# A change to a kernel

A Trainium2 kernel in Tile. Each change is traced through the code before it is run; then its result is given, and at the end why.

## The inputs

From the reference program:

~~~python
D_MODEL = 1024
BATCH = 1
SEQ = 2048
DEPTH = 1
HEAD_DIM = 64
D_ATTN = D_MODEL // 2
D_RWKV = D_MODEL - D_ATTN
N_Q_HEADS = D_ATTN // HEAD_DIM
N_KV_HEADS = max(1, N_Q_HEADS // 4)
Q_PER_KV = N_Q_HEADS // N_KV_HEADS
D_KV = N_KV_HEADS * HEAD_DIM
WINDOW = 128
BLOCK = 128
N_BUCKETS = 32
MAX_DISTANCE = 128
N_RWKV_HEADS = D_RWKV // HEAD_DIM
LORA_DECAY = 64
LORA_ICLR = 64
LORA_GATE = 128
RWKV_COLS = 3 * D_RWKV + LORA_DECAY + LORA_ICLR + LORA_GATE
RWKV_SPLITS = (D_RWKV, 2 * D_RWKV, 3 * D_RWKV, 3 * D_RWKV + LORA_DECAY, 3 * D_RWKV + LORA_DECAY + LORA_ICLR)
D_IN = D_ATTN + 2 * D_KV + RWKV_COLS
D_FF = 4 * D_MODEL
CONV_WIDTH = 3
NORM_EPS = 1e-6
GN_EPS = 64e-5
NEG_INF = -1e30
kernel_name = "hymba_swa_sink_rwkv7_convffn_sandwich"
_drawn_inputs = setup_inputs
def setup_inputs(seed: int = 0) -> dict:
    key = jax.random.key(seed)
    ks = jax.random.split(key, 24)
    L = DEPTH
    nrm = lambda k, shape, s: jax.random.normal(k, shape, jnp.float32) * s
    return {
        "x": jax.random.normal(ks[0], (BATCH, SEQ, D_MODEL), jnp.float32),
        "norm_mix_pre": 1.0 + nrm(ks[1], (L, D_MODEL), 0.02),
        "norm_mix_post": 1.0 + nrm(ks[2], (L, D_MODEL), 0.02),
        "norm_ffn_pre": 1.0 + nrm(ks[3], (L, D_MODEL), 0.02),
        "norm_ffn_post": 1.0 + nrm(ks[4], (L, D_MODEL), 0.02),
        "w_in": nrm(ks[5], (L, D_MODEL, D_IN), D_MODEL ** -0.5),
        "rel_bias": nrm(ks[6], (N_BUCKETS, N_Q_HEADS), 0.5),
        "sinks": nrm(ks[7], (L, N_Q_HEADS), 0.5),
        "rwkv_shift_mix": jax.random.uniform(ks[8], (L, RWKV_COLS), jnp.float32),
        "w0": jax.random.uniform(ks[9], (L, D_RWKV), jnp.float32, -5.0, 0.0),
        "w_decay_up": nrm(ks[10], (L, LORA_DECAY, D_RWKV), 0.5 * LORA_DECAY ** -0.5),
        "a0": nrm(ks[11], (L, D_RWKV), 0.1),
        "w_iclr_up": nrm(ks[12], (L, LORA_ICLR, D_RWKV), 0.5 * LORA_ICLR ** -0.5),
        "w_gate_up": nrm(ks[13], (L, LORA_GATE, D_RWKV), LORA_GATE ** -0.5),
        "k_k": 0.85 + nrm(ks[14], (L, D_RWKV), 0.05),
        "k_a": 1.0 + nrm(ks[15], (L, D_RWKV), 0.05),
        "r_k": nrm(ks[16], (L, N_RWKV_HEADS, HEAD_DIM), 0.1),
        "ln_x_g": 1.0 + nrm(ks[17], (L, D_RWKV), 0.02),
        "ln_x_b": nrm(ks[18], (L, D_RWKV), 0.02),
        "w_out": nrm(ks[19], (L, D_MODEL, D_MODEL), D_MODEL ** -0.5),
        "w_ffn_up": nrm(ks[20], (L, D_MODEL, 2 * D_FF), D_MODEL ** -0.5),
        "conv_w": nrm(ks[21], (L, CONV_WIDTH, 2 * D_FF), CONV_WIDTH ** -0.5),
        "conv_b": nrm(ks[22], (L, 2 * D_FF), 0.02),
        "w_ffn_down": nrm(ks[23], (L, D_FF, D_MODEL), D_FF ** -0.5),
    }
def setup_inputs(seed=0):
    import zlib
    import numpy as np
    out = dict(_drawn_inputs(seed))
    spreads = {}
    factors = {'norm_mix_post': 3.38,
     'norm_ffn_pre': 3.603,
     'norm_ffn_post': 17.528,
     'sinks': 43.048,
     'ln_x_g': 3.685,
     'ln_x_b': 3.771,
     'conv_b': 3.479}
    for name, (base, spread) in spreads.items():
        noise = np.random.default_rng([zlib.crc32(name.encode()), seed]).standard_normal(out[name].shape)
        drawn = base * np.exp(spread * noise) if base else spread * noise
        out[name] = __import__('jax').numpy.asarray(drawn.astype(out[name].dtype))
    for name, factor in factors.items():
        out[name] = (out[name] * factor).astype(out[name].dtype)
    return out
~~~

## The kernel

This version passes the check below. Parts that the changes do not touch are left out, as marked.

~~~python
import math
from contextlib import ExitStack
import concourse.bass as bass
import concourse.tile as tile
from concourse import mybir
from concourse.masks import make_identity
from concourse._compat import with_exitstack
F32 = mybir.dt.float32
F32R = mybir.dt.float32r
AF = mybir.ActivationFunctionType
ALU = mybir.AluOpType
AX = mybir.AxisListType
PSUM = bass.MemoryType.PSUM
P = 128
D = 1024
SEQ = 2048
FF = 4096
EPS = 1e-6
GN_EPS = 64e-5
C = 64
H = 8
def mm3(nc, out, terms, first=True, last=True):
    n = len(terms)
    for i, (l, r) in enumerate(terms):
        for j, (a, b) in enumerate(((l[0], r[0]), (l[0], r[1]), (l[1], r[0]))):
            nc.tensor.matmul(out=out, lhsT=a, rhs=b, start=first and i == 0 and j == 0,
                             stop=last and i == n - 1 and j == 2)
def bcast_rows(ap, n=P):
    return bass.AP(tensor=ap.tensor, offset=ap.offset, ap=[[0, n]] + [list(a) for a in ap.ap[1:]])
def split(nc, hi, lo, raw):
    nc.scalar.copy(out=hi, in_=raw)
    nc.vector.tensor_tensor(out=lo, in0=raw, in1=hi, op=ALU.subtract)
def rstd(nc, pool, ss, scale, eps, mhalf, tag):
    n = ss.shape[1]
    v = pool.tile([P, n], F32, tag=tag + "v", name=tag + "v")
    nc.gpsimd.tensor_scalar(out=v, in0=ss, scalar1=scale, scalar2=eps, op0=ALU.mult, op1=ALU.add)
    r = pool.tile([P, n], F32, tag=tag + "r", name=tag + "r")
    nc.gpsimd.tensor_tensor(out=r, in0=v, in1=mhalf[:, :n], op=ALU.pow)
    return r
def bias_lines(nc, pool, psum, rel_bias, onehot, neg, line_d):
# ... lines 41 to 44 left out
    ln = pool("ln")[:H, :384]
    nc.sync.dma_start(out=ln, in_=bcast_rows(neg, H))
    pl = psum("pl")[:H, :384]
    nc.tensor.matmul(out=pl, lhsT=rb, rhs=oh, start=True, stop=True)
    nc.vector.tensor_tensor(out=ln, in0=pl, in1=ln, op=ALU.add)
    nc.sync.dma_start(out=line_d, in_=ln[:, None, :].to_broadcast([H, P, 384]))
def hsum(nc, pool, tag, h2t, hq, k):
    t = pool.tile([P, 2, 2, 512], F32, tag=tag, name="hs")
    nc.sync.dma_start(out=t, in_=h2t.rearrange("(a k) p (b n) -> p k a b n", a=2, b=2)[:, k])
    sub = nc.gpsimd.tensor_tensor
    sub(out=t[:, 0, 0], in0=t[:, 0, 1], in1=t[:, 0, 0], op=ALU.subtract)
    sub(out=t[:, 0, 1], in0=t[:, 1, 1], in1=t[:, 0, 1], op=ALU.subtract)
    sub(out=t[:, 1, 1], in0=t[:, 1, 1], in1=t[:, 0, 0], op=ALU.subtract)
    sub(out=t[:, 1, 0], in0=t[:, 1, 0], in1=t[:, 1, 1], op=ALU.subtract)
    nc.sync.dma_start(out=hq.rearrange("a b p k n -> p k a b n")[:, k], in_=t)
def conv_consts(nc, cw, pt, conv_w, conv_b, rows, ident):
    nc.sync.dma_start(out=rows[:, 0, :], in_=conv_w[0:2, :].rearrange("w (j p) -> (w j) p", p=P))
    nc.sync.dma_start(out=rows[0:64, 1, :], in_=conv_w[2, :].rearrange("(j p) -> j p", p=P))
    nc.sync.dma_start(out=rows[64:128, 1, :], in_=conv_b.rearrange("(j p) -> j p", p=P))
# ... lines 64 to 72 stand in the diff
    with ExitStack() as es:
        rp = es.enter_context(tc.tile_pool(name="dr", bufs=2))
        def places(st, ids, side):
            bps.update({i: st.enter_context(tc.tile_pool(name=f"d{i}", bufs=1, side=side)) for i in ids})
        bps = {}
        places(es, (0, 1), "left")
        ep = es.enter_context(tc.tile_pool(name="de", bufs=1, side="right"))
        places(es, range(4, 14), "right")
        pss = [es.enter_context(tc.tile_pool(name=f"dp{i}", bufs=1, space=PSUM)) for i in range(8)]
# ... lines 82 to 154 stand in the diff
            def hsrc(half, j):
                b = h2t[half].rearrange("(a k) p (b n) -> a b p k n", a=2, b=2)
                q = hq[half]
                return (b[0, 0], b[1, 0], q[1, 1], q[0, 0], b[1, 1], q[0, 1], q[1, 0])[j]
            raws, wops, hops = {}, {}, {}
            def hload(half, j):
                t = rp.tile([P, 4, 512], F32, name="hr")
                nc.sync.dma_start(out=t, in_=hsrc(half, j))
                raws["h", half, j] = t
            def hprep(half, j):
                hi, lo = big(2 * j, "hh"), big(2 * j + 1, "hl")
                r = raws.pop(("h", half, j))
                n = HPIECE if half == 0 else 4
                for k in range(0, 4, n):
                    split(nc, hi[:, k:k + n], lo[:, k:k + n], r[:, k:k + n])
                hops[half, j] = hi, lo
            def wload(n):
                t = rp.tile([P, 4, 512], F32, name="wr")
                for b in range(2):
                    col = b * NU + n % NU
# ... lines 175 to 177 left out
            def wprep(n, j):
                r = raws[n]
                t = r[0]
                tt = nc.gpsimd.tensor_tensor
                if j == 0:
                    src = t[:, 0]
                    for i in range(2):
                        r.append(wp.tile([P, 512], F32, name="s", bufs=3))
                    tt(out=r[1], in0=t[:, 2], in1=t[:, 3], op=ALU.add)
                    tt(out=r[2], in0=r[1], in1=t[:, 0], op=ALU.subtract)
                elif j == 1:
                    src = t[:, 1]
                elif j == 2:
                    src = r[2]
                    tt(out=t[:, 2], in0=t[:, 0], in1=t[:, 2], op=ALU.subtract)
                elif j == 3:
                    src = r[1]
                    tt(out=t[:, 1], in0=t[:, 1], in1=r[2], op=ALU.subtract)
                else:
                    src = t[:, j - 3]
                hi = wp.tile([P, 4, P], F32R, name="wh")
# ... lines 199 to 210 stand in the diff
                nc.vector.tensor_copy(out=u[:, 0:2], in_=halo[:, col, :])
                us_[n, b] = u
                return u
            def conv(n, b):
                col = b * NU + n % NU
# ... lines 216 to 253 stand in the diff
            slots += [pos[k] for k in sorted(pos)]
            wload(0)
            wload(1)
            for j in range(7):
                hload(0, j)
                if j < LEAD:
                    wprep(*slots[j])
                hprep(0, j)
            for p, (n, j) in enumerate(slots):
                if p + LEAD < len(slots):
                    m, i = slots[p + LEAD]
                    wprep(m, i)
                    if i == 6 and m + 2 < N:
                        wload(m + 2)
                product(n, j)
                post(n, j)
                if n < 4 and j == 6:
                    hsum(nc, rp, "hr", h2t[1], hq[1], n)
                if n == NU - 2 and j == 2:
# ... lines 273 to 359 stand in the diff
    SB = 512
    NT = SB // P
    NC = SB // C
    with ExitStack() as es:
        xp = es.enter_context(tc.tile_pool(name="ax", bufs=2))
        cp = es.enter_context(tc.tile_pool(name="ac", bufs=1))
        hp_ = es.enter_context(tc.tile_pool(name="ah", bufs=1))
        wp = es.enter_context(tc.tile_pool(name="aw", bufs=2))
        ep = es.enter_context(tc.tile_pool(name="ae", bufs=1))
        ps_l = es.enter_context(tc.tile_pool(name="apl", bufs=2, space=PSUM))
        ps_s = es.enter_context(tc.tile_pool(name="aps", bufs=1, space=PSUM))
        ps_m = es.enter_context(tc.tile_pool(name="apm", bufs=1, space=PSUM))
        ps_p = es.enter_context(tc.tile_pool(name="app", bufs=2, space=PSUM))
        ps_x = es.enter_context(tc.tile_pool(name="apx", bufs=2, space=PSUM))
        NE = 6
        def E(name, tag="e", bufs=NE, dtype=F32):
            return ep.tile([P, SB], dtype, tag=tag, name=name, bufs=bufs)
        xv = x.rearrange("(t p) d -> t p d", p=P)
        wv = w_in.rearrange("(k p) f -> p k f", p=P)
        first = [ep.tile([P, D], F32, tag=t, name="x0") for t in ("md", "mp", "w", "tf")]
        gpre = cp.tile([P, D], F32, name="gpre")
        for tt, t in enumerate(first):
# ... lines 382 to 385 left out
        def load_x(sb):
            raw = hp_.tile([P, 8, SB], F32, name="hr")
            hrs[sb] = raw
            for tt in range(NT):
                if sb == 0:
                    xt = first[tt]
                else:
                    xt = xp.tile([P, D], F32, name="xt")
                    nc.sync.dma_start(out=xt, in_=xv[sb * NT + tt])
                junk = xp.tile([P, D], F32, name="junk", bufs=1)
                ss = xp.tile([P, 1], F32, name="ss")
                nc.scalar.activation(out=junk, in_=xt, func=AF.Square, accum_out=ss)
                rs = rstd(nc, xp, ss, 1.0 / D, EPS, mhalf, "an")
                nc.vector.scalar_tensor_tensor(out=xt, in0=xt, scalar=rs, in1=gpre, op0=ALU.mult, op1=ALU.mult)
                for q in range(2):
                    pt = ps_x.tile([P, 4, P], F32, name="hx")
                    for k in range(4):
                        nc.tensor.transpose(out=pt[:, k, :], in_=xt[:, (q * 4 + k) * P:(q * 4 + k + 1) * P], identity=ident)
                    nc.any.tensor_copy(out=raw[:, q * 4:q * 4 + 4, tt * P:(tt + 1) * P], in_=pt)
                yield
        for _ in load_x(0):
# ... lines 407 to 419 left out
        half = cp.tile([P, 12], F32, name="half")
        nc.vector.tensor_scalar(out=half[:, 0:8], in0=vec[:, 0:8], scalar1=0.5, scalar2=None, op0=ALU.mult)
        nc.vector.tensor_scalar(out=half[:, 8:12], in0=k_a, scalar1=0.5, scalar2=None, op0=ALU.mult)
        hw0, ha0, hka = half[:, 0:4], half[:, 4:8], half[:, 8:12]
        omix = cp.tile([P, 14], F32, name="omix")
        nc.vector.tensor_scalar(out=omix, in0=mix, scalar1=-1.0, scalar2=1.0, op0=ALU.mult, op1=ALU.add)
        wl2, wup = [], []
        for h, w in ((0, w_decay), (1, w_iclr)):
            raw = ep.tile([P, 512], F32, tag="e", name="wraw", bufs=NE)
            nc.sync.dma_start(out=raw[0:64], in_=w)
            nc.sync.dma_start(out=raw[64:128], in_=w)
            hi = cp.tile([P, 512], F32R, name=f"wup{h}")
            nc.scalar.copy(out=hi, in_=raw)
            lo = cp.tile([P, 512], F32R, name=f"wlo{h}")
            nc.vector.tensor_tensor(out=lo, in0=raw, in1=hi, op=ALU.subtract)
            wl2.append(lo)
            wup.append(hi)
        raw = ep.tile([P, 512], F32, tag="e", name="wraw", bufs=NE)
        nc.sync.dma_start(out=raw, in_=w_gate)
        wgh = cp.tile([P, 512], F32R, name="wgh")
        wgl = cp.tile([P, 512], F32R, name="wgl")
        split(nc, wgh, wgl, raw)
# ... lines 442 to 452 left out
        reset = cp.tile([P, SB], F32, name="reset")
# ... lines 454 to 457 left out
        halo = cp.tile([P, 14], F32, name="halo")
        nc.vector.memset(halo, 0.0)
        def segment(sb, nxt):
            t0 = sb * SB
            h = []
            for k in range(8):
                hi = hp_.tile([P, SB], F32R, name="hh", bufs=8)
                lo = hp_.tile([P, SB], F32R, name="hl", bufs=8)
                split(nc, hi, lo, hrs[sb][:, k, :])
                h.append((hi, lo))
            def proj(cols):
                raw = wp.tile([P, 8, P], F32, name="wr")
                w = P // len(cols)
                for i, c in enumerate(cols):
                    nc.sync.dma_start(out=raw[:, :, i * w:(i + 1) * w], in_=wv[:, :, c:c + w])
                hi = wp.tile([P, 8, P], F32R, name="wh")
                lo = wp.tile([P, 8, P], F32R, name="wl")
                split(nc, hi, lo, raw)
                u = ps_p.tile([P, SB], F32, name="pj")
                mm3(nc, u, [((hi[:, k, :], lo[:, k, :]), h[k]) for k in range(8)])
                return u
            def shifted(i, tag="sh", bufs=5):
                u = proj([768 + i * P])
                s = ep.tile([P, SB + 1], F32, name="ps", tag="ps", bufs=2)
                nc.scalar.copy(out=s[:, 0:1], in_=halo[:, i:i + 1])
                nc.scalar.copy(out=s[:, 1:], in_=u)
                t1 = E("t1", tag, bufs)
                nc.scalar.activation(out=t1, in_=u, func=AF.Copy, scale=omix[:, i:i + 1])
                nc.scalar.copy(out=halo[:, i:i + 1], in_=s[:, SB:])
                nc.vector.scalar_tensor_tensor(out=t1, in0=s[:, :SB], scalar=mix[:, i:i + 1], in1=t1, op0=ALU.mult, op1=ALU.add)
                return t1
            def lora(*terms):
                u = ps_l.tile([P, SB], F32, name="lo")
                for j, (lhsT, rhs) in enumerate(terms):
                    nc.tensor.matmul(out=u, lhsT=lhsT, rhs=rhs, start=j == 0, stop=j == len(terms) - 1)
                return u
            def token_major(v, name, tag):
# ... lines 495 to 498 left out
                nc.scalar.copy(out=vt, in_=pt)
                return vt
            ch = lambda t: t.rearrange("p (c t) -> p c t", t=C)
            cs = slice(sb * NC, (sb + 1) * NC)
            lr, gas, kps, mts, held = [], [], [], [], {}
            md = ep.tile([P, 32, 32], F32, name="md")
            def lowrank():
                z = shifted(12)
                nc.scalar.activation(out=z[0:64], in_=z[0:64], func=AF.Tanh)
                zw = ep.tile([P, SB], F32R, name="zw")
                za = ep.tile([P, SB], F32R, name="za")
                nc.scalar.copy(out=zw[0:64], in_=z[0:64])
# ... lines 511 to 560 left out
            def pairs(hp):
# ... lines 562 to 564 left out
                u = ps_l.tile([P, NT, P], F32, tag="lo", name="rb")
# ... lines 566 to 617 left out
            def invert():
# ... lines 619 to 637 left out
                for h2 in range(2):
# ... lines 639 to 646 left out
                    for i, n, mt, c in ns:
                        for h in range(2):
                            x0, x1 = slice(h * 64, h * 64 + 32), slice(h * 64 + 32, h * 64 + 64)
# ... lines 650 to 652 left out
                    for h in range(2):
                        x1 = slice(h * 64 + 32, h * 64 + 64)
                        nc.scalar.copy(out=zs[x1], in_=z[x1])
                    z = ps_x.tile([P, 16, 32], F32, tag="hx", name="pz")
                    for i, n, mt, c in ns:
                        for h in range(2):
                            x0, x1 = slice(h * 64, h * 64 + 32), slice(h * 64 + 32, h * 64 + 64)
# ... lines 660 to 667 left out
            def attn(i):
                ts = slice(t0, t0 + SB)
# ... lines 670 to 702 left out
        bias_lines(nc, E, lambda name: ps_l.tile([P, SB], F32, tag="lo", name=name), *bias)
# ... lines 704 to 711 left out
def phase_b(ctx, tc, i, x, w_out, g_mix, g_ffn, sinks, tri, ident, mhalf, gc, line_d, x1, h2t, hq, cw, conv_w, conv_b):
# ... lines 713 to 715 left out
    with ExitStack() as es:
        kp = es.enter_context(tc.tile_pool(name="bk", bufs=2))
        sp = es.enter_context(tc.tile_pool(name="bs", bufs=2))
        ap_ = es.enter_context(tc.tile_pool(name="ba", bufs=1))
        wp = es.enter_context(tc.tile_pool(name="bw", bufs=1, side="right"))
        cp = es.enter_context(tc.tile_pool(name="bc", bufs=1, side="right"))
        rp = es.enter_context(tc.tile_pool(name="br", bufs=1, side="right"))
        op = es.enter_context(tc.tile_pool(name="bo", bufs=1, side="right"))
        fp = es.enter_context(tc.tile_pool(name="bf", bufs=2, side="right"))
# ... lines 725 to 735 left out
        def load(ci):
            ar = kp.tile([P, 4, P], F32, name="ar", bufs=3)
# ... lines 738 to 742 left out
            uv = kp.tile([P, 4, 2, C], F32, name="uv", bufs=3)
            ts = slice(ci * C, (ci + 1) * C)
# ... lines 745 to 748 left out
        def prepare(ci, got):
            ar, bk, tf, uv = load(ci)
# ... lines 751 to 807 left out
        def finish(n, os_, rw):
            ts = slice(n * P, (n + 1) * P)
            gp = fp.tile([P, 4, P], F32, name="gp", bufs=1)
            nc.sync.dma_start(out=gp, in_=i["gp"].rearrange("h p t -> p h t")[:, :, ts])
            ad = fp.tile([P, 4, P], F32, name="ad", bufs=1)
            nc.sync.dma_start(out=ad, in_=i["ad"].rearrange("h p t -> p h t")[:, :, ts])
            o = os_[n].rearrange("p c a v -> p (c a) v")
            mu = fp.tile([P, H], F32, name="mu")
            nc.vector.tensor_reduce(out=mu, in_=o, axis=AX.X, op=ALU.add)
            nc.vector.tensor_scalar(out=mu, in0=mu, scalar1=1.0 / C, scalar2=None, op0=ALU.mult)
            oc = fp.tile([P, H, C], F32, name="oc", bufs=1)
            nc.vector.tensor_tensor(out=oc, in0=o, in1=mu[:, :, None].to_broadcast([P, H, C]), op=ALU.subtract)
            sq = fp.tile([P, H, C], F32, name="sq", bufs=1)
            nc.scalar.activation(out=sq, in_=oc, func=AF.Square)
            vr = fp.tile([P, H], F32, name="vr")
            nc.vector.tensor_reduce(out=vr, in_=sq, axis=AX.X, op=ALU.add)
            rs = rstd(nc, fp, vr, 1.0 / C, GN_EPS, mhalf, "gn")
            nc.gpsimd.tensor_tensor(out=oc, in0=oc, in1=rs[:, :, None].to_broadcast([P, H, C]), op=ALU.mult)
            yield
            pt = (ps_m.tile([P, 4, P], F32, tag="m", name="pgt") if n < NBL - 1 else
                  ps_c.tile([P, 512], F32, tag="ch", name="pgt").rearrange("p (a t) -> p a t", t=P))
            for c in range(2):
                for hp in range(4):
                    for h in range(2):
                        nc.tensor.matmul(out=pt[hsl[h], hp, c * C:(c + 1) * C], lhsT=oc[hsl[h], c * 4 + hp, :],
                                         rhs=ident[hsl[h], hsl[h]], start=True, stop=True)
            co = fp.tile([P, 4, P], F32, name="co", tag="sq", bufs=1)
            nc.vector.tensor_tensor(out=co, in0=pt, in1=gp, op=ALU.mult)
            nc.vector.tensor_tensor(out=co, in0=co, in1=ad, op=ALU.add)
            rw[n] = rp.tile([P, 4, P], F32R, name="rh", bufs=2), rp.tile([P, 4, P], F32R, name="rl", bufs=2)
            split(nc, *rw[n], co)
            yield
# ... lines 840 to 848 left out
        def attention(n, at):
# ... lines 850 to 871 left out
            for kv in range(2):
                hs = slice(kv * 4, kv * 4 + 4)
# ... lines 874 to 876 left out
                for g2 in range(2):
                    sc = ps_a.tile([P, 2, 256], F32, tag="at", name="sc")
                    for j in range(2):
                        lhsT = qs[kv][:, g2 * 2 + j, :]
                        nc.tensor.matmul(out=sc[:, j, lo:], lhsT=lhsT, rhs=khs[kv][:, lo:], start=j == 0, stop=False)
                        nc.tensor.matmul(out=sc[:, j, lo:], lhsT=lhsT, rhs=kls[kv][:, lo:], start=False, stop=j == 1)
                    for j in range(2):
                        g = g2 * 2 + j
                        h = kv * 4 + g
                        nc.vector.tensor_tensor_reduce(out=pr[:, g, lo:], in0=sc[:, j, lo:], in1=bias[:, h, lo:], scale=1.0,
                                                       scalar=snk[:, h:h + 1], op0=ALU.add, op1=ALU.max, accum_out=mx[:, g:g + 1])
                nm = ap_.tile([P, 4], F32, name="nm", bufs=2)
                nc.vector.tensor_scalar(out=nm, in0=mx, scalar1=-1.0, scalar2=None, op0=ALU.mult)
                ex = ap_.tile([P, 4], F32, name="ex", bufs=2)
                nc.vector.tensor_tensor(out=ex, in0=snk[:, hs], in1=nm, op=ALU.add)
# ... lines 892 to 894 left out
                nc.vector.tensor_tensor(out=sm, in0=sm, in1=ex, op=ALU.add)
                nc.vector.reciprocal(out=sm, in_=sm)
                for g in range(4):
                    nc.vector.tensor_scalar(out=pr[:, g, lo:], in0=pr[:, g, lo:], scalar1=sm[:, g:g + 1], scalar2=None, op0=ALU.mult)
                prs.append(pr)
                yield
            for kv in range(2):
                for hf in range(lo // P, 2):
                    pt = ps_a.tile([P, 4, P], F32, tag="at", name="pt")
# ... lines 904 to 906 left out
                    nc.scalar.copy(out=s, in_=pt)
                    pts[kv, hf] = s
                yield
            po = ps_a.tile([P, 4, P], F32, tag="at", name="po")
# ... lines 911 to 913 left out
            at[n] = rp.tile([P, 4, P], F32R, name="ath", bufs=3), rp.tile([P, 4, P], F32R, name="atl", bufs=3)
            split(nc, *at[n], po)
            yield
        w = []
        for k in range(8):
            raw = op.tile([P, D], F32, tag=("xt", "mx", "h")[k % 3], name="wraw")
            if k < 4:
                nc.sync.dma_start(out=raw[0:64], in_=w_out[k * 64:(k + 1) * 64, :])
                nc.sync.dma_start(out=raw[64:128], in_=w_out[256 + k * 64:256 + (k + 1) * 64, :])
            else:
                nc.sync.dma_start(out=raw, in_=w_out[k * P:(k + 1) * P, :])
            hi, lo = wp.tile([P, D], F32R, name=f"wh{k}"), wp.tile([P, D], F32R, name=f"wl{k}")
            split(nc, hi, lo, raw)
            w.append((hi, lo))
        g1 = cp.tile([P, D], F32, name="g1")
        nc.sync.dma_start(out=g1, in_=bcast_rows(g_mix))
        g2 = cp.tile([P, D], F32, name="g2")
        nc.sync.dma_start(out=g2, in_=bcast_rows(g_ffn))
        xv = x.rearrange("(t p) d -> t p d", p=P)
        x1v = x1.rearrange("(t p) d -> t p d", p=P)
        h2v = [t.rearrange("k p t -> p k t") for t in h2t]
        def project(n, at, rw):
            xt = op.tile([P, D], F32, name="xt")
            nc.sync.dma_start(out=xt, in_=xv[n])
            mx = op.tile([P, D], F32, name="mx")
            for dh in range(2):
                ds = slice(dh * 512, (dh + 1) * 512)
                m = ps_m.tile([P, 512], F32, tag="m", name="m")
                for half, (hi, lo) in enumerate((at[n], rw[n])):
                    mm3(nc, m, [((hi[:, k, :], lo[:, k, :]), (w[half * 4 + k][0][:, ds], w[half * 4 + k][1][:, ds])) for k in range(4)],
                        first=half == 0, last=half == 1)
                    if half == 0:
                        yield
                nc.scalar.copy(out=mx[:, ds], in_=m)
                if dh == 0:
                    yield
            h = op.tile([P, D], F32, name="h")
            ss = op.tile([P, 1], F32, name="ss", bufs=2)
            nc.scalar.activation(out=h, in_=mx, func=AF.Square, accum_out=ss)
            rs = rstd(nc, op, ss, 1.0 / D, EPS, mhalf, "c1")
            nc.vector.scalar_tensor_tensor(out=mx, in0=mx, scalar=rs, in1=g1, op0=ALU.mult, op1=ALU.mult)
            nc.vector.tensor_tensor(out=xt, in0=xt, in1=mx, op=ALU.add)
            nc.sync.dma_start(out=x1v[n], in_=xt)
            ss = op.tile([P, 1], F32, name="ss", bufs=2)
            nc.scalar.activation(out=h, in_=xt, func=AF.Square, accum_out=ss)
            rs = rstd(nc, op, ss, 1.0 / D, EPS, mhalf, "c1")
            nc.vector.scalar_tensor_tensor(out=h, in0=xt, scalar=rs, in1=g2, op0=ALU.mult, op1=ALU.mult)
# ... lines 961 to 963 left out
            for q in range(2):
# ... lines 965 to 967 left out
                part = hT[:, q * 4:q * 4 + 4, :] if n < NBL - 3 else rp.tile([P, 4, P], F32, tag=("ath", "atl")[q], name="hTq", bufs=3)
                nc.scalar.copy(out=part, in_=pt)
# ... lines 970 to 974 left out
        at, rw, fins, pros, os_ = {}, {}, {}, {}, {}
        for n in range(NBL + 3):
# ... lines 977 to 983 left out
            if 0 <= n - 1 < NBL:
                gens["f"] = finish(n - 1, os_, rw)
# ... lines 986 to 989 left out
            for step in (ORDER if n < NBL else TAIL).split():
                g = gens.get(step)
                if g is not None:
                    next(g, None)
            if n == 10:
                hes = ExitStack()
                hs = hes.enter_context(tc.tile_pool(name="bh", bufs=1))
            if 11 <= n < 15:
                hsum(nc, hs, "hs", h2t[0], hq, n - 11)
            if n == 15:
                hes.close()
            if n == 4:
                rows = op.tile([P, D], F32, tag="xt", name="rows")[:, :2 * P].rearrange("p (i f) -> p i f", i=2)
                conv_consts(nc, cw, ps_m.tile([P, 4, P], F32, tag="m", name="ct")[:, :2], conv_w, conv_b, rows, ident)
ORDER = "c0 f m c0 t m c0 p0 a a c1 m p0 p0 a c1 m f c1 p1 a a p1 p1"
TAIL = "f m m m f t m"
@with_exitstack
def hybrid_layer(ctx, tc, a, c, out):
    nc = tc.nc
    cp = ctx.enter_context(tc.tile_pool(name="const", bufs=1))
    dp = ctx.enter_context(tc.tile_pool(name="dram", bufs=1, space=bass.MemoryType.DRAM))
    ident = cp.tile([P, P], F32, name="ident")
    make_identity(nc, ident)
    mhalf = cp.tile([P, 32], F32, name="mhalf")
    nc.vector.memset(mhalf, -0.5)
    gc = cp.tile([P, 4, SEQ // C], F32, name="gc")
    s = {k: dp.tile(list(v), F32, name="d_" + k) for k, v in A_OUT.items()}
    line = dp.tile([H, P, 384], F32, name="d_line")
# ... lines 1018 to 1024 stand in the diff
            c["tri"], ident, mhalf, gc, s, (a["rel_bias"], c["onehot"], c["neg"], line))
    kp = ctx.enter_context(tc.tile_pool(name="conv", bufs=1))
    cw = kp.tile([P, 256], F32, name="cw")
    halo = kp.tile([P, 64, 2], F32, name="halo")
    nc.gpsimd.memset(halo, 0.0)
# ... lines 1030 to 1036 stand in the diff
def _constants():
    import numpy as np
    rel = 255 - np.arange(384)
    win = (rel >= 0) & (rel < 128)
    n = np.maximum(rel, 0)
    big = 16 + (np.log(np.maximum(n, 1).astype(np.float32) / np.float32(16)) / np.float32(math.log(8.0)) * np.float32(16)).astype(np.int32)
    bucket = np.where(n < 16, n, np.minimum(big, 31))
    onehot = ((np.arange(32)[:, None] == bucket[None]) & win[None]).astype(np.float32)
    neg = np.where(win, 0, -1e30).astype(np.float32)[None]
    p, t = np.arange(128)[:, None] % 64, np.arange(128)[None]
    tri = np.where(t < 64, p < t, p <= t - 64).astype(np.float32)
    return {"onehot": onehot, "neg": neg, "tri": tri}
def kernel(**inputs):
    import numpy as np
    import concourse.bacc as bacc
    from concourse.bass_utils import run_bass_kernel_spmd
    nc = bacc.Bacc("TRN2", target_bir_lowering=False, num_devices=1)
    arrays, a, c = {}, {}, {}
    for group, d in (({n: inputs[n] for n in _INS}, a), (_constants(), c)):
# ... lines 1056 to 1059 left out
    out = nc.dram_tensor("out_0", (1, SEQ, D), F32, kind="ExternalOutput").ap()
# ... lines 1061 to 1064 left out
~~~

## The check

Each version is built for the chip and then run in the instruction-level simulator with its race detector on. The run must end, and the outputs must be finite and agree with the reference within bounds. A version can fail by a data race, a semaphore race, a deadlock, NaN or inf, wrong values, a read of memory that it has not written, or a refusal by the build. The simulator fills memory that was never written with NaN and refuses most reads of bytes that still belong to an earlier tile. Tile gives a tile its slot at its first write; tiles of one tag take their slots in the order in which the code first writes them, while other ready work may be reordered; a deadlock over slots is found when the kernel is built.

## Change 1, to the kernel above

~~~diff
--- before.py
+++ after.py
@@ -64,9 +64,10 @@
     for i in range(2):
         nc.tensor.transpose(out=pt[:, i, :], in_=rows[:, i, :], identity=ident)
     nc.vector.tensor_copy(out=cw.rearrange("p (i f) -> p i f", i=2), in_=pt)
-LEAD = 6
+LEAD = 5
+WB = 6
 HPIECE = 2
-def phase_d(ctx, tc, x1, h2t, w_up, cw, halo, w_down, g_post, mhalf, out, hq, act):
+def phase_d(ctx, tc, x1, h2t, w_up, cw, halo, w_down, g_post, mhalf, out, hq, act, td):
     nc = tc.nc
     SB = 1024
     NU = FF // P
@@ -82,73 +83,48 @@
         w0c, w1c, w2c, bc = (cw[:, i * 64:(i + 1) * 64] for i in range(4))
         def big(i, name, dtype=F32R):
             return bps[i].tile([P, 4, 512], dtype, tag="t", name=name)
-        def bank():
-            pss.append(pss.pop(0))
-            return pss[-1].tile([P, 512], F32, tag="b", name="b")
-        G = 8
-        NG = NU // G
+        def bank(i):
+            return pss[i].tile([P, 512], F32, tag="b", name="b")
         NH = SEQ // SB
-        ORD = ("P1", "P5", "P7", "P6", "P2", "P3", "P4")
-        OPS = {"P1": ("A11", "B11"), "P5": ("A21", "B11"), "P7": ("A11", "B12"), "P6": ("A11", "B11"),
-               "P2": ("A12", "B21"), "P3": ("A12", "B22"), "P4": ("A22", "B21")}
-        AFTER = {"P1": (("B11", "B12", "B11"), ("A11", "A11", "A21"), ("A21", "A22", "A21+"), ("B12", "B22", "B12")),
-                 "P7": (("B11", "B22", "B11"), ("A11", "A22", "A11")),
-                 "P2": (("A12", "A12", "A11"), ("B21", "B21", "B11"))}
-        FREE = {"P5": ("A21",), "P7": ("B12",), "P2": ("A11", "B11"), "P3": ("A12", "B22"), "P4": ("A22", "B21")}
-        wdv = w_down.rearrange("(j c p) d -> j p c d", p=P, c=G // 2)
+        KC = 8
+        ORD = ("P5", "P3", "P2", "P1", "P6", "P7", "P4")
+        AIDX = {"P5": 0, "P6": 1, "P7": 2, "P3": 3, "P1": 4, "P2": 5, "P4": 6}
+        CHAIN = ("P3", "P6", "P7", "P4")
+        wdv = w_down.rearrange("(m c p) (d n) -> c d p m n", p=P, c=2, d=2)
         outv = out.rearrange("(t p) d -> t p d", p=P)
         x1v = x1.rearrange("(t p) d -> t p d", p=P)
-        ACC = ({"P1": 10, "P5": 12, "P7": 2, "P6": 3, "P2": 13, "P3": 11}, {"P1": 10, "P5": 2, "P7": 3, "P6": 13, "P2": 11, "P3": 12})
-        PARTS = ((4, 5, 6, 7), (0, 1, 8, 9))
-        XT = {"A21": 8, "B12": 10, "A11": 12, "B11": 14}
-        raw, dops, acc, pools, phases = {}, {}, {}, {}, []
-        for h in range(NH):
-            for g in range(NG):
-                phases += [(h, g, p) for p in ORD]
-        def dload(h, g, x, q=None):
-            r, c = int(x[1]) - 1, int(x[2]) - 1
-            if x[1:] == "11":
-                t = rp.tile([P, 4, 512], F32, name="hr")
-            elif x[:2] == "A2":
-                t = rp.tile([P, 4, 512], F32, name="wr")
-            elif (h, g, x) == (0, 0, "B12"):
-                t = big(ACC[0]["P3"], x, F32)
-            else:
-                t = pools["raw"].tile([P, 4, 512], F32, name=x)
-            if x[0] == "A":
-                src = act[g].rearrange("(b c) p t -> b p c t", b=2)[c, :, :, h * SB + r * 512:h * SB + r * 512 + 512]
-            else:
-                src = wdv[g * 2 + r][:, :, c * 512:c * 512 + 512]
-            (q or nc.sync).dma_start(out=t, in_=src)
-            raw[x] = t
+        phases = [(p, k) for p in ORD for k in range(KC)]
+        raw, dops = {}, {}
+        OPL = ((0, 1, 4), (5, 6, 7))
+        def dload(i):
+            if i >= len(phases):
+                return
+            p, k = phases[i]
+            ar = rp.tile([P, 2, 2, 512], F32, tag="hr", name="ar")
+            for h in range(NH):
+                nc.sync.dma_start(out=ar[:, h], in_=act[h][k][AIDX[p]].rearrange("m p t -> p m t"))
+            br = rp.tile([P, 2, 2, 512], F32, tag="wr", name="br")
+            w = lambda c, d: wdv[c, d, :, 2 * k:2 * k + 2, :]
+            t = lambda j: td[k][j].rearrange("m p n -> p m n")
+            src = {"P5": (w(0, 1), w(0, 0)), "P3": (w(1, 1),), "P2": (w(1, 0),), "P1": (w(0, 0),), "P6": (w(1, 1), t(0)),
+                   "P7": (w(1, 1), w(0, 1)), "P4": (w(1, 0), t(1))}[p]
+            for j, a in enumerate(src):
+                nc.sync.dma_start(out=br[:, j], in_=a)
+            if len(src) == 2:
+                nc.gpsimd.tensor_tensor(out=br[:, 0], in0=br[:, 0], in1=br[:, 1], op=ALU.subtract)
+            if p in ("P5", "P6"):
+                nc.sync.dma_start(out=t(p == "P6"), in_=br[:, 0])
+            raw[i] = ar, br
         def dprep(i):
             if i >= len(phases):
                 return
-            h, g, p = phases[i]
-            ops = []
-            for y, x in enumerate(OPS[p]):
-                hi, lo = (big(PARTS[i % 2][y * 2 + z], "do") for z in range(2))
-                split(nc, hi, lo, raw[x])
-                ops += [hi, lo]
-            dops[i] = ops
-            if i and p in AFTER:
-                dsums(p)
-            if i - ORD.index(p) + 7 < len(phases):
-                h2, g2, _ = phases[i - ORD.index(p) + 7]
-                for x in FREE.get(p, ()):
-                    dload(h2, g2, x)
-            else:
-                for x in FREE.get(p, ()):
-                    if x in XT:
-                        t = (rp.tile([P, 4, 512], F32, name="wr" if x[0] == "A" and x[1] == "2" else "hr") if x != "B12" else
-                             pools["raw"].tile([P, 4, 512], F32, name=x))
-                        pools["x"](t, XT[x], 2)
-        def dsums(p, i=0, j=4):
-            for o, a, b in AFTER[p][i:j]:
-                eng = nc.vector if o == "B11" else nc.gpsimd
-                eng.tensor_tensor(out=raw[o], in0=raw[a], in1=raw[b[:3]], op=ALU.add if b[3:] else ALU.subtract)
+            ar, br = raw.pop(i)
+            ah, al, b = (big(j, "do") for j in OPL[i % 2])
+            split(nc, b[:, 0:2], b[:, 2:4], br[:, 0])
+            split(nc, ah, al, ar.rearrange("p h k t -> p (h k) t"))
+            dops[i] = ah, al, b
         with ExitStack() as us:
-            wp = us.enter_context(tc.tile_pool(name="dw", bufs=7))
+            wp = us.enter_context(tc.tile_pool(name="dw", bufs=WB))
             places(us, (2, 3), "left")
             tp = us.enter_context(tc.tile_pool(name="dt", bufs=1, side="right"))
             wv = w_up.rearrange("(k p) f -> p k f", p=P)
@@ -199,12 +175,20 @@
                 lo = wp.tile([P, 4, P], F32R, name="wl")
                 split(nc, hi.rearrange("p k f -> p (k f)"), lo.rearrange("p k f -> p (k f)"), src)
                 wops[n, j] = hi, lo
-            banks, sums, us_, ys = {}, {}, {}, {}
+            banks, sums, us_, ys, even = {}, {}, {}, {}, {}
+            turn = [0]
             def product(n, j):
                 (wh, wl), (hh, hl) = wops.pop((n, j)), hops[n // NU, j]
-                o = bank()
-                mm3(nc, o, [((wh[:, k, :], wl[:, k, :]), (hh[:, k, :], hl[:, k, :])) for k in range(4)])
-                banks[n, j] = o
+                if j == 0:
+                    banks[n, "a"] = bank(n % 3)
+                elif j in (1, 3):
+                    banks[n, "b"] = bank(3 + turn[0] % 5)
+                    turn[0] += 1
+                o = banks[n, "b" if j in (1, 3, 4) else "a"]
+                for k in range(4):
+                    for i, (a, b) in enumerate(((wh, hh), (wh, hl), (wl, hh))):
+                        nc.tensor.matmul(out=o, lhsT=a[:, k, :], rhs=b[:, k, :], start=j in (0, 1, 3) and k == 0 and i == 0,
+                                         stop=k == 3 and i == 2, skip_group_check=True)
             def utile(n, b):
                 col = b * NU + n % NU
                 u = ep.tile([P, SB + 2], F32, name="ug" if b == 0 else "uv")
@@ -216,38 +200,47 @@
                 u = us_.pop((n, b))
                 if n < NU:
                     nc.vector.tensor_copy(out=halo[:, col, :], in_=u[:, SB:])
-                y = tp.tile([P, SB], F32, name="yg" if b == 0 else "yv", bufs=2 - b)
+                y = tp.tile([P, SB], F32, name="yg" if b == 0 else "yv", bufs=3 - 2 * b)
                 nc.scalar.activation(out=y, in_=u[:, 2:], func=AF.Identity, scale=w2c[:, col:col + 1], bias=bc[:, col:col + 1])
                 nc.vector.scalar_tensor_tensor(out=y, in0=u[:, 1:SB + 1], scalar=w1c[:, col:col + 1], in1=y, op0=ALU.mult, op1=ALU.add)
                 nc.vector.scalar_tensor_tensor(out=y, in0=u[:, 0:SB], scalar=w0c[:, col:col + 1], in1=y, op0=ALU.mult, op1=ALU.add)
                 return y
             def post(n, j):
                 half, ff = divmod(n, NU)
-                def add(out, a, b):
-                    nc.vector.tensor_tensor(out=out, in0=a, in1=b, op=ALU.add)
-                o = banks[n, j] if j == 3 else banks.pop((n, j))
-                if j == 0:
-                    sums[n] = ep.tile([P, 512], F32, name="sum", bufs=2)
-                    nc.scalar.copy(out=sums[n], in_=o)
+                a, b = banks.get((n, "a")), banks.get((n, "b"))
+                def add(out, x, y):
+                    nc.vector.tensor_tensor(out=out, in0=x, in1=y, op=ALU.add)
+                if j in (0, 2, 3):
+                    sums[n, j] = ep.tile([P, 512], F32, name="sum", bufs=3)
+                    nc.scalar.copy(out=sums[n, j], in_=b if j == 3 else a)
                 elif j == 1:
-                    add(utile(n, 0)[:, 2:514], sums[n], o)
-                elif j == 2:
-                    add(sums[n], sums[n], o)
-                elif j == 3:
-                    add(us_[n, 0][:, 514:], sums[n], o)
+                    add(utile(n, 0)[:, 2:514], sums.pop((n, 0)), b)
                 elif j == 4:
-                    add(us_[n, 0][:, 514:], us_[n, 0][:, 514:], o)
+                    add(us_[n, 0][:, 514:], sums.pop((n, 2)), b)
                     ys[n] = conv(n, 0)
                     nc.scalar.activation(out=ys[n], in_=ys[n], func=AF.Gelu_apprx_tanh)
                 elif j == 5:
-                    add(sums[n], sums[n], o)
-                    add(utile(n, 1)[:, 514:], sums[n], banks.pop((n, 3)))
+                    add(utile(n, 1)[:, 514:], sums.pop((n, 3)), a)
                 else:
-                    add(us_[n, 1][:, 2:514], sums.pop(n), o)
+                    nc.scalar.copy(out=us_[n, 1][:, 2:514], in_=a)
                     yv = conv(n, 1)
                     y = ys.pop(n)
                     nc.vector.tensor_tensor(out=y, in0=y, in1=yv, op=ALU.mult)
-                    nc.sync.dma_start(out=act[ff // 8][ff % 8, :, half * SB:(half + 1) * SB], in_=y)
+                    k, m = ff // 4, ff // 2 % 2
+                    dst = act[half][k][:, m].rearrange("j p t -> p j t")
+                    if ff % 2 == 0:
+                        nc.sync.dma_start(out=dst[:, 4], in_=y[:, :512])
+                        even[0] = y
+                        return
+                    nc.sync.dma_start(out=dst[:, 5:7], in_=y.rearrange("p (j t) -> p j t", j=2))
+                    e = even.pop(0)
+                    s = rp.tile([P, 4, 512], F32, tag="hr", name="sa")
+                    V, Q = nc.vector.tensor_tensor, nc.gpsimd.tensor_tensor
+                    Q(out=s[:, 2], in0=e[:, :512], in1=e[:, 512:], op=ALU.subtract)
+                    V(out=s[:, 0], in0=e[:, 512:], in1=y[:, 512:], op=ALU.add)
+                    V(out=s[:, 1], in0=s[:, 0], in1=e[:, :512], op=ALU.subtract)
+                    Q(out=s[:, 3], in0=y[:, :512], in1=s[:, 1], op=ALU.subtract)
+                    nc.sync.dma_start(out=dst[:, 0:4], in_=s)
             N = 2 * NU
             slots = [(n, j) for j in range(7) for n in range(2)]
             pos = {14 * (n // 2) + 2 * j + n % 2 * 7: (n, j) for n in range(2, N) for j in range(7)}
@@ -273,87 +266,85 @@
                     hload(1, 0)
                 if n == N - 1:
                     if j == 0:
-                        dload(0, 0, "A11")
-                        dload(0, 0, "B11")
-                    elif j == 2:
+                        dload(0)
+                    elif j == 3:
                         dprep(0)
-                        dload(0, 0, "A21")
-                        dload(0, 0, "A22")
-                    elif j == 4:
-                        dload(0, 0, "B12")
-                        dsums("P1", 0, 3)
-                    elif j == 5:
-                        dprep(1)
+                        dload(1)
                 if n == NU - 1:
                     hprep(1, j)
                     if j < 6:
                         hload(1, j + 1)
         with ExitStack() as ds_:
             places(ds_, (2, 3), "left")
-            pools["raw"] = ds_.enter_context(tc.tile_pool(name="dq", bufs=1))
-            pools["acc"] = ds_.enter_context(tc.tile_pool(name="da", bufs=1))
             fp = ds_.enter_context(tc.tile_pool(name="df", bufs=1, side="right"))
-            for x in ("B22", "A12", "B21"):
-                dload(0, 0, x, nc.scalar)
-            dsums("P1", 3)
             sp = ds_.enter_context(tc.tile_pool(name="ds", bufs=4, side="right"))
             gpost = ep.tile([P, SB + 2], F32, tag="ug", name="gpost")[:, :D]
             nc.sync.dma_start(out=gpost, in_=bcast_rows(g_post))
             ssq = fp.tile([P, 2, SEQ // P], F32, name="ssq")
-            xts = {}
-            def xload(slot, t, n):
-                xt = slot.rearrange("p (a b) d -> p a (b d)", b=2)
-                nc.sync.dma_start(out=xt[:, :n], in_=x1v[t:t + n].rearrange("t p d -> p t d"))
-                for i in range(n):
-                    xts[t + i] = xt[:, i]
-            pools["x"] = xload
-            def square(t, i, d, o, eng):
-                junk = ep.tile([P, 512], F32, tag="sum", name="junk", bufs=2)
+            xts, acc = {}, {}
+            APL = {"C22": (2, 3), "C12": (8, 9), "C11": (10, 11)}
+            def xload(t):
+                xts[t] = fp.tile([P, D], F32, name="xt", bufs=3)
+                nc.sync.dma_start(out=xts[t], in_=x1v[t])
+            def square(t, i, o):
+                junk = ep.tile([P, 512], F32, tag="sum", name="junk", bufs=3)
                 nc.scalar.activation(out=junk, in_=o, func=AF.Square, accum_out=ssq[:, i, t:t + 1])
-                eng.tensor_tensor(out=o, in0=o, in1=gpost[:, d * 512:d * 512 + 512], op=ALU.mult)
+            def scale(d, o):
+                nc.gpsimd.tensor_tensor(out=o, in0=o, in1=gpost[:, d * 512:d * 512 + 512], op=ALU.mult)
             def finish(t, parts):
-                if t not in xts:
-                    xload(fp.tile([P, 2, 512], F32, name="xt", bufs=2), t, 1)
                 xt = xts.pop(t)
                 nc.gpsimd.tensor_tensor(out=ssq[:, 0, t:t + 1], in0=ssq[:, 0, t:t + 1], in1=ssq[:, 1, t:t + 1], op=ALU.add)
                 rs = rstd(nc, sp, ssq[:, 0, t:t + 1], 1.0 / D, EPS, mhalf, "dn")
                 for i, o in enumerate(parts):
                     ds = slice(i * 512, i * 512 + 512)
-                    nc.vector.scalar_tensor_tensor(out=o, in0=o, scalar=rs, in1=xt[:, ds], op0=ALU.mult, op1=ALU.add)
+                    if o.space == PSUM:
+                        r = ep.tile([P, 512], F32, tag="sum", name="r", bufs=3)
+                        nc.vector.scalar_tensor_tensor(out=r, in0=o, scalar=rs, in1=gpost[:, ds], op0=ALU.mult, op1=ALU.mult)
+                        nc.vector.tensor_tensor(out=r, in0=r, in1=xt[:, ds], op=ALU.add)
+                        o = r
+                    else:
+                        nc.vector.scalar_tensor_tensor(out=o, in0=o, scalar=rs, in1=xt[:, ds], op0=ALU.mult, op1=ALU.add)
                     nc.sync.dma_start(out=outv[t][:, ds], in_=o)
-            def merge(*pairs):
-                for eng, o, a in pairs:
-                    eng.tensor_tensor(out=acc[o], in0=acc[o], in1=acc[a], op=ALU.add)
-            V, Q = nc.vector, nc.gpsimd
-            MERGE = {"P1": ((Q, "P2", "P1"), (Q, "P6", "P1")), "P5": ((Q, "P3", "P5"),),
-                     "P6": ((V, "P3", "P6"), (V, "P7", "P6"), (Q, "P4", "P7"), (Q, "P5", "P7"))}
-            for i, (h, g, p) in enumerate(phases):
-                if i:
-                    dprep(i + 1)
-                ah, al, bh, bl = dops.pop(i)
-                if g == 0:
-                    acc[p] = big(ACC[h][p], "acc", F32) if p in ACC[h] else pools["acc"].tile([P, 4, 512], F32, name="acc4")
-                for q in range(4):
-                    pd = bank()
-                    ts = slice(q * P, q * P + P)
-                    mm3(nc, pd, [((ah[:, c, ts], al[:, c, ts]), (bh[:, c], bl[:, c])) for c in range(4)])
-                    o = acc[p][:, q]
-                    if g == 0:
-                        nc.scalar.copy(out=o, in_=pd)
-                    else:
-                        nc.vector.tensor_tensor(out=o, in0=o, in1=pd, op=ALU.add)
-                    t = h * 8 + q
-                    if g == NG - 1 and p in ("P2", "P3", "P4"):
-                        square(t + 4 * (p == "P4"), p == "P3", p == "P3", o, Q if p == "P2" else V)
-                        if p == "P3":
-                            finish(t, [acc[x][:, q] for x in ("P2", "P3")])
+            bks = {}
+            for i, (p, k) in enumerate(phases):
+                dprep(i + 1)
+                dload(i + 2)
+                ah, al, b = dops.pop(i)
+                last = k == KC - 1
+                if last and p in ("P6", "P4"):
+                    for q in range(3):
+                        xload(4 * (p == "P4") + q)
+                for h in range(NH):
+                    for q in range(4):
+                        n = h * 4 + q
+                        if k == 0 and p not in CHAIN:
+                            bks[n] = bank(n)
+                        for m in range(2):
+                            a = slice(q * P, q * P + P)
+                            for j, (x, y) in enumerate(((ah, m), (ah, 2 + m), (al, m))):
+                                nc.tensor.matmul(out=bks[n], lhsT=x[:, 2 * h + m, a], rhs=b[:, y], start=k == 0 and p not in CHAIN and m == 0 and j == 0,
+                                                 stop=last and m == 1 and j == 2, skip_group_check=True)
+                        if not last:
+                            continue
+                        t = h * 8 + q + 4 * (p in ("P7", "P4"))
+                        name = {"P5": "C22", "P3": "C12", "P2": "C11", "P1": "C11", "P6": "C12", "P7": "C22", "P4": "C21"}[p]
                         if p == "P4":
-                            finish(t + 4, [acc[x][:, q] for x in ("P4", "P5")])
-                if g == NG - 1 and p in MERGE:
-                    merge(*MERGE[p])
-                    if p == "P6":
-                        for q in range(4):
-                            square(h * 8 + 4 + q, 1, 1, acc["P5"][:, q], Q)
+                            square(t, 0, bks[n])
+                            finish(t, [bks[n], acc["C22", h][:, q]])
+                        else:
+                            if q == 0 and p in ("P5", "P3", "P2"):
+                                acc[name, h] = big(APL[name][h], "acc", F32)
+                            o = acc[name, h][:, q]
+                            if p in ("P5", "P3", "P2"):
+                                nc.scalar.copy(out=o, in_=bks[n])
+                            else:
+                                nc.vector.tensor_tensor(out=o, in0=o, in1=bks[n], op=ALU.add)
+                                square(t, p != "P1", o)
+                                scale(p != "P1", o)
+                            if p == "P6":
+                                finish(t, [acc["C11", h][:, q], o])
+                        if p in ("P6", "P4") and n < 5:
+                            xload((n + 3) // 4 * 8 + (n + 3) % 4 + 4 * (p == "P4"))
 CDEC = math.exp(-0.5)
 def phase_a(ctx, tc, x, g_pre, w_in, vecs, w_decay, w_iclr, w_gate, tri, ident, mhalf, gc, o, bias):
     nc = tc.nc
@@ -1018,7 +1009,8 @@
     x1 = dp.tile([SEQ, D], F32, name="d_x1")
     h2t = [dp.tile([8, P, SEQ // 2], F32, name=f"d_h2t{j}") for j in range(2)]
     hq = [dp.tile([2, 2, P, 4, 512], F32, name=f"d_hq{j}") for j in range(2)]
-    act = [dp.tile([8, P, SEQ], F32, name=f"d_act{j}") for j in range(4)]
+    act = [[dp.tile([7, 2, P, 512], F32, name=f"d_act{h}_{k}") for k in range(8)] for h in range(2)]
+    td = [dp.tile([2, 2, P, 512], F32, name=f"d_td{k}") for k in range(8)]
     x = a["x"][0]
     vecs = [a[n].rearrange("l h n -> (l h n)") if n == "r_k" else a[n][0] for n in _VECS]
     phase_a(ctx, tc, x, a["norm_mix_pre"], a["w_in"][0], vecs, a["w_decay_up"][0], a["w_iclr_up"][0], a["w_gate_up"][0],
@@ -1030,7 +1022,7 @@
     phase_b(ctx, tc, s, x, a["w_out"][0], a["norm_mix_post"], a["norm_ffn_pre"], a["sinks"], c["tri"], ident, mhalf, gc, line, x1, h2t, hq[0],
             cw, a["conv_w"][0], a["conv_b"][0])
     phase_d(ctx, tc, x1, h2t, a["w_ffn_up"][0], cw, halo, a["w_ffn_down"][0], a["norm_ffn_post"],
-            mhalf, out[0], hq, act)
+            mhalf, out[0], hq, act, td)
 _VECS = ["w0", "a0", "k_k", "k_a", "r_k", "ln_x_g", "ln_x_b", "rwkv_shift_mix"]
 _INS = ["x", "norm_mix_pre", "norm_mix_post", "norm_ffn_pre", "norm_ffn_post", "w_in", "rel_bias", "sinks",
         "w_decay_up", "w_iclr_up", "w_gate_up", "w_out", "w_ffn_up", "conv_w", "conv_b", "w_ffn_down"] + _VECS
~~~

### Trace

1. The diff, hunk by hunk.
 - Hunk 1: `LEAD` 6→5, `WB = 6`, and `phase_d` gains `td`.
 - Hunk 2: `bank(i)` names a fixed PSUM pool. The down stage becomes seven products of eight `KC` steps, with operands from `act`/`td` through tags `hr`/`wr` and big tiles `OPL`. Pool `dw` goes to 6 bufs.
 - Hunk 3: `product` accumulates in PSUM, key "a" in banks 0–2 and key "b" in banks 3–7.
 - Hunk 4: `yg` has 3 bufs. `sum` has 3 bufs and is now keyed `(n, j)` for j in 0, 2, 3. `act` holds seven prepared A operands.
 - Hunk 5: the down loop runs with `bks`, `acc`, `xts`.
 - Hunks 6–7: DRAM tiles `act`, `td` and the call.

2. Space in the up stage, in bytes per partition.
 - `dr`: 2×(8192+8192) = 32768. Fourteen big tiles: 114688.
 - `de`: ug 4104 + uv 4104 + sum 3×2048 = 14352.
 - `dw`: s 3×2048 + 6×(2048+2048) = 30720. `dt`: 3×4096+4096 = 16384.
 - Constants: `ident` 512, `mhalf` 128, `gc` 512, `cw` 1024, `halo` 512 = 2688.
 - The total is 211600. The Trainium skill's SBUF page gives about 208 KiB usable. It fits with about 1,200 to spare, and padding of the two 4104-byte tiles does not use that up.

3. Up-stage algebra, against the removed lines.
 - Old u0[0:512] = P0+P1. New: `sums.pop((n, 0))` plus "b" = P1. Equal.
 - Old u0[512:] = P0+P2+P3+P4. New: `sums(n,2)` = P0+P2, and "b" after j=4 = P3+P4. Equal.
 - Old u1[512:] = P0+P2+P5+P3. New: `sums(n,3)` = P3, copied before j=4, and "a" = P0+P2+P5. Equal.
 - Old u1[0:512] = P0+P2+P5+P6. New: "a" after j=6. Equal.

4. PSUM flags. `start=j in (0, 1, 3) and k == 0 and i == 0` clears a bank only when it is newly taken. The Trainium skill's PSUM page says a matmul without `first_mm` adds where the bit is set, and allows a synchronised read in mid-group. Each group has a bank to itself, so no other group's clear reaches it. The consequence is a new order: the j=4 matmuls write the bank that the `nc.scalar.copy(out=sums[n, j], in_=b ...)` of j=3 reads, so product(n,4) must follow post(n,3).

5. Bank reuse. "a" uses n%3. With `pos`, n=2 sits at 14..26, n=3 at 21..33, n=4 at 28..40 and n=5 at 35..47, so bank 2 is free for n=5. For "b", the first four go (0,1)→3, (1,1)→4, (0,3)→5, (1,3)→6. No conflict at the start.

6. Slots of tag `sum`, first trips. `slots = [(n, j) for j in range(7) for n in range(2)]` interleaves (0,0),(1,0),(0,1),(1,1),(0,2),(1,2),(0,3),(1,3),(0,4)… The first writes of `sum` are therefore (0,0),(1,0),(0,2),(1,2),(0,3),(1,3), with `bufs=3`. Question: is a slot free at (0,3)?
 - (0,0) takes slot 0, (1,0) slot 1, (0,2) slot 2.
 - post(0,1) reads sums(0,0) and releases slot 0, so (1,2) takes slot 0. Nothing blocks (1,2): product(1,2) accumulates in "a" after the copy in post(1,0).
 - (0,3) then needs the release of (1,0), (0,2) or (1,2).

7. Who releases (1,0)? post(1,1): `add(utile(n, 0)[:, 2:514], sums.pop((n, 0)), b)`. `utile` makes `u = ep.tile([P, SB + 2], F32, name="ug" if b == 0 else "uv")`, with no bufs of its own, in `ep`, the pool "de" with `bufs=1`. The one ug slot is held by us_[0,0] from post(0,1). Its last readers are in `conv(0, 0)`, called in post(0,4). So (1,0) stays held until post(0,4) has run its conv.

8. Who releases (0,2)? post(0,4): `add(us_[n, 0][:, 514:], sums.pop((n, 2)), b)`. This needs "b" = P3+P4, so product(0,4). By step 4 product(0,4) waits for the copy of post(0,3), which is the very write that lacks a slot.

9. Who releases (1,2)? post(1,4), which reads us_[1,0]. That tile has no ug slot until conv(0,0). Moreover product(1,4) waits for the copy of (1,3), which comes after (0,3) in the tag's order. Held as well.

10. The circle is closed: copy (0,3) → a `sum` slot → post(0,4), directly for (0,2) or through ug for (1,0) → product(0,4) → copy (0,3). Can reordering break it? Tiles of one tag are first written in code order, so (1,2) may not be passed by (0,3), and the other edges are data or slot edges. Even if spare work such as `wprep` runs ahead, it releases no `sum` slot. In the earlier code one sum per n was enough: two slots for n=0 and 1, and product (0,4) had its own rotated bank and awaited no copy of P3. The count of live sums has gone from two to four ((1,0),(0,2),(1,2),(0,3)) with three slots.

11. Other places, briefly.
 - `sa` in tag "hr" takes a transient slot among `hload`, `hsum` and the down loads. Its write needs only `e` and `y`, and yg has three slots.
 - Down stage: `bks[n] = bank(n)` restarts at P5, P3, P2, P1, while P6, P7, P4 continue on P1's banks. The sums give C11 = P2+P1, C12 = P3+(P1+P6), C22 = P5+(P1+P6+P7), C21 = P1+P6+P7+P4. This is the Winograd form.
 - `td[k][0]` is stored at P5 and read at P6; `td[k][1]` is stored at P6 and read at P4. Each is written before it is read.
 - `finish` reads PSUM with one PSUM input on VectorE, which is legal. Pool operands stay in SBUF.

12. Weighing. The slot circle at the first pair of columns does not depend on timing and is found when the kernel is built, before any value is produced. Space fits, and the arithmetic is otherwise consistent. The forecast is a deadlock over the `sum` slots in the up stage, with copy (0,3) as the write that can never be placed.

Verdict before the run: it deadlocks (chance of passing: 5 in 100).

### Result

The version deadlocked.

~~~text
DeadlockException: Deadlock detected!
Tile ug_13976 (needed by I-13977, InstTensorCopy from kernel.py::195) is waiting for a slot of tag 'ug' (without tag= or offset=, a tile's tag is its name) of pool 'de' (bufs=1); all of that tag's slots are held by ug_13956.
Tile uv_14145 (needed by I-14146, InstTensorCopy from kernel.py::195) is waiting for a slot of tag 'uv' (without tag= or offset=, a tile's tag is its name) of pool 'de' (bufs=1); all of that tag's slots are held by uv_14125.
Tile sum_14032 (needed by I-14033, InstTensorCopy from kernel.py::215) is waiting for a slot of tag 'sum' (without tag= or offset=, a tile's tag is its name) of pool 'de' (bufs=3); all of that tag's slots are held by sum_13936, sum_13995, sum_14013.
Tile wr_14302 (needed by I-14303, InstDMACopy from kernel.py::151) is waiting for a slot of tag 'wr' (without tag= or offset=, a tile's tag is its name) of pool 'dr' (bufs=2); all of that tag's slots are held by wr_14038, wr_14060.
Tile wh_14221 (needed by I-14223, InstTensorCopy from kernel.py::31) is waiting for a slot of tag 'wh' (without tag= or offset=, a tile's tag is its name) of pool 'dw' (bufs=6); all of that tag's slots are held by wh_13959, wh_13979, wh_14034, wh_14056, wh_14129, wh_14184.
Tile b_14305 (needed by I-14306, InstMatmult from kernel.py::190) is waiting for a slot of tag 'b' (without tag= or offset=, a tile's tag is its name) of pool 'dp0' (bufs=1); all of that tag's slots are held by b_13903.
If the tiles on a line above must be live at the same time, raise bufs= for their tag or give some of them another tag.
  line 1053, in kernel: with tile.TileContext(nc, schedule_with_timeline_sim=True) as tc:
~~~

## Trying a fix

Steps 6 to 10 found this fault. The message's sum_14032 is the copy of (0,3); the holders sum_13936, sum_13995 and sum_14013 are (1,0), (0,2) and (1,2), in pool `de` with bufs=3. The repair must place (0,3) before (1,2); a fourth slot needs 2048 bytes against about 1,200 spare.

~~~diff
--- before.py
+++ after.py
@@ -244,4 +244,5 @@
             N = 2 * NU
             slots = [(n, j) for j in range(7) for n in range(2)]
+            slots[5], slots[6] = slots[6], slots[5]
             pos = {14 * (n // 2) + 2 * j + n % 2 * 7: (n, j) for n in range(2, N) for j in range(7)}
             slots += [pos[k] for k in sorted(pos)]
~~~

Copy (0,3) now takes the third slot beside (1,0) and (0,2). Then post(0,4) frees (0,2) and the ug slot, so (1,2) can be written, post(1,1) frees (1,0), and (1,3) follows. From n=2 on the staggered order holds three sums at most. No bytes are added and the bank turns stay the same. The risk is a slot or value fault in the down stage that this deadlock hid; its operand sums and bank chains recount correctly. Chance of passing: 80 in 100.

The patched version passed the check.

The run confirms that the swap removes the slot circle in the check; it was not run on a chip. The patch cures the fault and gives up only one step of the alternation between columns 0 and 1.

"The repair must place (0,3) before (1,2)" is too strong: a fourth `sum` slot, with `WB` and `LEAD` lowered by one for space, should also open it, but no run tested that.

## Why change 1 failed

The rule, from the code and the stated slot rule: first writes of a tag keep code order, and a slot frees only after its tile's last access, read or write. The build therefore deadlocks when every slot of the tag is held by a tile whose last reader depends, directly or through other waits, on the write that needs a slot. A last reader that only stands later in the code is no fault: in the patched version (1,2) waits for the slot of (0,2), which post(0,4) frees without needing (1,2).

In the passing kernel the same interleaving was safe: one sum per n in two slots, and P3 and P4 in separate banks.

On a chip. The build stops while the instructions are being ordered, so no program exists and nothing reaches a chip.

The trace in hindsight. Steps 6 to 10 decided it and hold.

Step 11 is false on the down stage: "restarts at P5, P3, P2, P1". `CHAIN = ("P3", "P6", "P7", "P4")` contains P3, so P3 accumulates on P5's banks and P5, P2 and P1 restart. Hence "C12 = P3+(P1+P6)" should be P5+P3+P1+P6, which agrees with the removed `MERGE` sums. It did not touch the verdict.

Step 11's claim that the `sa` slot in tag "hr" is transient was not traced; the run of the patched version settles it for the build. The banks of step 5 recount correctly, as do the 211600 bytes of step 2.

To carry over. When a change keeps more tiles of a tag live, or makes a later step wait for a write to one of them, as the accumulation in a bank that must be copied first does here, list the tag's first writes in code order. Check that for each write some slot is free or is released without depending on that write, and follow the waits through other tags, one-slot tiles such as `ug` included.
